# A change to a kernel

A Trainium2 kernel in raw Bass. Each change is traced through the code before it is run; then its result is given, and at the end why.

## The inputs

From the reference program:

~~~python
D_MODEL = 2048
BATCH = 1
SEQ = 256
DEPTH = 1
N_Q_HEADS = 16
N_KV_HEADS = 4
Q_GROUP = N_Q_HEADS // N_KV_HEADS
HEAD_DIM = 128
WINDOW = 128
BLOCK = 128
ATTN_WIDTH = N_Q_HEADS * HEAD_DIM
KV_WIDTH = N_KV_HEADS * HEAD_DIM
SSM_WIDTH = D_MODEL // 2
SSM_GROUP = 16
SSM_GROUPS = SSM_WIDTH // SSM_GROUP
SSM_STATE = 64
DT_MIN = 1e-3
DT_MAX = 1e-1
PEER_HEADS = 8
N_KEYS = 128
N_EXPERTS = N_KEYS * N_KEYS
PEER_QDIM = 256
PEER_HALF = PEER_QDIM // 2
PEER_TOPK = 16
PEER_TOKEN_BLOCK = 128
RMS_EPS = 1e-6
IN_WIDTH = ATTN_WIDTH + 2 * KV_WIDTH + SSM_WIDTH + 2 * D_MODEL
IN_SPLITS = (ATTN_WIDTH, ATTN_WIDTH + KV_WIDTH, ATTN_WIDTH + 2 * KV_WIDTH,
             ATTN_WIDTH + 2 * KV_WIDTH + SSM_WIDTH,
             ATTN_WIDTH + 2 * KV_WIDTH + SSM_WIDTH + D_MODEL)
MIX_WIDTH = D_MODEL
ATTN_WIDTH_2 = MIX_WIDTH // 2
REC_WIDTH = MIX_WIDTH - ATTN_WIDTH_2
N_ATTN_HEADS = 8
V_HEAD_DIM = ATTN_WIDTH_2 // N_ATTN_HEADS
QK_NOPE_DIM = 128
QK_ROPE_DIM = 64
Q_BLOCK = 128
def setup_inputs(seed=0):
    out = dict(first_inputs(seed))
    for name, value in second_inputs(seed + 1).items():
        if name != "x":
            out[name + "_2"] = value
    return out
def setup_inputs(seed=0):
    import zlib
    import numpy as np
    out = dict(_drawn_inputs(seed))
    spreads = {}
    factors = {'mix_norm_g': 3.569,
     'q_norm_g': 6.414,
     'k_norm_g': 6.442,
     'attn_sink': 3.943,
     'ssm_a_re': 64.0,
     'q_norm_g_2': 2.703,
     'k_head_norm_g_2': 2.68,
     'b_rgate_2': 6.192,
     'b_igate_2': 2.901,
     'ffn_norm_g_2': 7.547,
     'ssm_b_re': 2.902,
     'ssm_b_im': 2.893,
     'ssm_c_re': 2.805,
     'ssm_c_im': 2.923,
     'ffn_norm_g': 4.398,
     'conv_b_2': 3.257,
     'attn_out_norm_g_2': 2.903,
     'rec_out_norm_g_2': 2.909}
    for name, (base, spread) in spreads.items():
        noise = np.random.default_rng([zlib.crc32(name.encode()), seed]).standard_normal(out[name].shape)
        drawn = base * np.exp(spread * noise) if base else spread * noise
        out[name] = __import__('jax').numpy.asarray(drawn.astype(out[name].dtype))
    for name, factor in factors.items():
        out[name] = (out[name] * factor).astype(out[name].dtype)
    return out
~~~

## The kernel

This version passes the check below. Parts that the changes do not touch are left out, as marked.

~~~python
from contextlib import ExitStack
import numpy as np
import concourse.bass as bass
from concourse import mybir
F32 = mybir.dt.float32
I32 = mybir.dt.int32
U32 = mybir.dt.uint32
ALU = mybir.AluOpType
ACT = mybir.ActivationFunctionType
AX = mybir.AxisListType.X
ds = bass.ds
P = 128
T = 256
NT = T // P
# ... lines 15 to 27 left out
PAIRS = 4
NKEY, TOPK, PH = 128, 16, 8
UNITS = NT * PH
TOK_G = P // TOPK
GRP = P // TOK_G
RING = 8
GATHERS = 2 * UNITS * TOPK
DENSE = 32
SKIP = 32768
Q_LORA, KV_LORA, ROPE, NH2 = 512, 256, 64, 8
NOPE = 128
QKD = NOPE + ROPE
W_C = Q_LORA + KV_LORA + ROPE
REC = 1024
CONV = 4
LRU_C = 8.0
ROPE_THETA = 10000.0
PI_A, PI_B = 6.28125, 0.0019340515136718750
PI_C = float(2 * np.pi - PI_A - PI_B)
R_U, R_QKV, R_GATE, R_GLU, R_AO, R_WO, R_PQ = 0, 1, 4, 8, 10, 12, 14
R_IN2, R_MID, R_WO2, R_PQ2 = 16, 19, 20, 22
B_U, B_QKV, B_GLU, B_AO, B_WO, B_PQ = 0, 1, 8, 12, 14, 16
B_IN2, B_UQ, B_WO2, B_PQ2 = 20, 23, 27, 31
BC = 128
CHUNKS = 2 * PH
QUERY_SLOTS = (0, 1, 2, 3, 6, 7)
MORE_USES = (1, 1, 1, 1, -2, -2, 0, 0)
def uses(b, r):
    return r + MORE_USES[b] if isinstance(r, int) and r >= R_IN2 else r
def query_slot(i, r_pq):
    b = QUERY_SLOTS[i % 6]
    return b, uses(b, r_pq) + i // 6
class Steps:
    def __init__(self, eng, sem):
        self.eng, self.sem, self.n = eng, sem, 0
    def add(self, ins):
        ins.then_inc(self.sem, 1)
        self.n += 1
        return self.n
    def wait(self, upto=None):
        upto = self.n if upto is None else upto
        if upto:
            self.eng.wait_ge(self.sem, upto)
    def link(self, ins):
        self.add(ins)
        self.wait()
    def clear(self):
        self.wait()
        self.eng.sem_clear(self.sem)
        self.n = 0
def down_place(u, k):
    return TOPK + (u - 1) * 2 * TOPK + 2 * k + 1 if u else k
def up_place(u, g):
    return TOPK + u * 2 * TOPK + 2 * g if u < UNITS - 1 else GATHERS - TOPK + g
def quarter_at(n):
# ... lines 83 to 93 stand in the diff
    return min(max(n - FIRST_UP, 0) * 4 // 3, 4 * DENSE)
def two_blocks(nc, a, out):
    ctx = ExitStack()
    with ctx:
        def sb(name, cols, dt=F32):
            return ctx.enter_context(nc.sbuf_tensor(name, [P, cols], dt))
        def sem(name):
            return ctx.enter_context(nc.semaphore(name))
        wring = sb("wring", SLOTS * SLOT)
        big = sb("big", SLOTS * SLOT)
        xs = sb("xs", NT * D)
        hs = sb("hs", NT * D)
        ht = sb("ht", KD * T)
        sc = sb("sc", 7168)
        cn = sb("cn", 912)
        wslot = wring[:, :].rearrange("p (s c) -> p s c", s=SLOTS)
        gslot = big[:, :].rearrange("p (s c) -> p s c", s=SLOTS)
        x = xs[:, :].rearrange("p (t c) -> p t c", t=NT)
        h = hs[:, :].rearrange("p (t c) -> p t c", t=NT)
        hT = ht[:, :].rearrange("p (k n) -> p k n", k=KD)
        uT = hs[:, 0:2048].rearrange("p (k n) -> p k n", k=SSM_K)
        yT = hs[:, 2048:4096].rearrange("p (k n) -> p k n", k=SSM_K)
        proj = big[:, 0:14336].rearrange("p (t c) -> p t c", t=NT)
        C_K, C_V, C_GA, C_GB = 2048, 2560, 3072, 5120
        ident = cn[:, 0:128]
        iota_t = cn[:, 128:384]
        mask_b = cn[:, 384:386]
        mask_c = cn[:, 416:544]
        quarter = cn[:, 544:546]
        nslope = cn[:, 546:562]
        sink = cn[:, 562:578]
        nsink = cn[:, 578:594]
        ssm_d = cn[:, 594:602]
        stat = cn[:, 602:634]
        iota16 = cn[:, 128:144]
        ones_c = cn[:, 636:637]
        par = cn[:, 640:752]
        tok_mod = cn[:, 752:760]
        tok_div = cn[:, 760:776]
        col_mask = cn[:, 776:904].rearrange("p (r c) -> p r c", r=4)
        row_a = cn[:, 904:912]
        psum = [ctx.enter_context(nc.psum_tensor(f"bank{i}", [P, 512], F32)) for i in range(8)]
        dense_bank = psum[0:4]
        tb = psum[4:6]
        mb = psum[6:8]
        x_loaded = sem("x_loaded")
        small_loaded = sem("small_loaded")
        wfull = [sem(f"wfull{b}") for b in range(SLOTS)]
        wused = [sem(f"wused{b}") for b in range(SLOTS)]
        pair_evac = [sem(f"pair_evac{g}") for g in range(2)]
        consts_ready = sem("consts_ready")
        gain_loaded = sem("gain_loaded")
        msq_ready = sem("msq_ready")
        rms_ready = sem("rms_ready")
        h_ready = sem("h_ready")
# ... lines 149 to 220 left out
        sel_ready = sem("selections_ready")
        hot_ready = sem("one_hots_ready")
        hot_mm = sem("dense_gates_multiplied")
        gate_copied = sem("dense_gates_copied")
        gate_done = sem("dense_gates_done")
        gate_evac = sem("dense_gates_evacuated")
# ... lines 227 to 268 left out
        def cut(base, sizes):
            at, res = base, []
# ... lines 271 to 324 left out
        w_blocks = sub(rBL).rearrange("p (b g c) -> p b g c", b=2, g=GRP)
# ... lines 326 to 471 left out
        def _(pool):
# ... lines 473 to 478 left out
            st.add(pool.affine_select(out=ident, in_=ident, compare_op=ALU.not_equal, fill=1.0, base=0,
                                      pattern=[[-1, P]], channel_multiplier=1))
            st.link(pool.iota(iota_t, pattern=[[1, T]], base=0, channel_multiplier=0,
# ... lines 482 to 502 left out
            st.link(pool.iota(dist, pattern=[[P, NT], [-1, T]], base=0, channel_multiplier=1,
# ... lines 504 to 506 left out
            for sign in (1, -1):
                st.link(pool.affine_select(out=dist, in_=dist, compare_op=ALU.is_ge, fill=HUGE, base=WINDOW,
                                           pattern=[[-sign * P, NT], [sign, T]], channel_multiplier=-sign))
            pool.sem_inc(dist_ready, 1)
            def slot_free(layer, m):
# ... lines 512 to 518 left out
                if m < TOPK:
                    pool.wait_ge(dots_done, layer * UNITS * TOPK + m + 1)
                elif m >= GATHERS - TOPK:
                    pool.wait_ge(up_used, layer * UNITS * GRP + m - (GATHERS - TOPK) + (UNITS - 1) * GRP + 1)
                elif (m - TOPK) % 2 == 0:
                    pool.wait_ge(up_used, layer * UNITS * GRP + (m - TOPK) // 2 + 1)
                else:
                    pool.wait_ge(dots_done, layer * UNITS * TOPK + TOPK + (m - TOPK) // 2 + 1)
# ... lines 527 to 532 left out
            def popularity_constants(layer):
# ... lines 534 to 536 left out
                st.link(pool.iota(chan, pattern=[[0, 1]], base=0, channel_multiplier=1,
                                  allow_small_or_imprecise_dtypes=True))
                st.link(pool.affine_select(out=below, in_=below, compare_op=ALU.is_gt, fill=0.0, base=0,
                                           pattern=[[-1, P]], channel_multiplier=1))
                pool.sem_inc(pop_const, 1)
            def gathers(layer, down, up):
                base = layer * UNITS
                for u in range(UNITS + 1):
                    for k in range(TOPK):
                        if u:
                            if k == 0:
                                pool.wait_ge(stage_t_ready, base + u)
                            i = (u - 1) * GRP + k
                            fetch(layer, up_place(u - 1, k), up, u_idx[:, i:i + 1])
                        if u < UNITS:
                            if k == 0:
                                pool.wait_ge(stage_ready, base + u + 1)
                            i = u * TOPK + k
# ... lines 555 to 565 left out
            for lo in (0, 2 * P):
                st.link(pool.affine_select(out=causal[:, lo:lo + P], in_=causal[:, lo:lo + P], compare_op=ALU.is_ge,
                                           fill=-HUGE, base=0, pattern=[[-1, P]], channel_multiplier=1))
# ... lines 569 to 572 left out
        def _(pe):
# ... lines 574 to 775 left out
            def turn_early(n):
                pe.wait_ge(spread_ready, n + 1)
                pe.matmul(tb[0][:, 256:256 + GRP], sub(rCA)[:, 0:P], tok_div, start=True, stop=True).then_inc(turned, 1)
            def query_chunk(layer, r_pq, b_pq, i):
# ... lines 780 to 782 left out
                for part in range(4):
# ... lines 784 to 791 left out
                        turn_keys(layer, part)
                    elif part == 0:
                        key_scores(layer, b_pq, i - 1)
                    elif (i, part) == (6, 1):
                        pe.wait_ge(keys_evac, 4 * layer + 4)
                        pe.wait_ge(pop_const, layer + 1)
                        sum_squares(layer, 0)
                    elif (i, part) == (8, 2):
                        sum_squares(layer, 1)
                    elif (i, part) == (9, 1):
                        turn_sums(layer)
                    elif (i, part) == (9, 3):
                        list_product(layer)
                    elif i in (11, 13) and part == 2:
                        turn_early(layer * UNITS + i // 2 - 5)
            def peer_scores(layer, r_pq, b_pq):
                transpose_tiles(h, h_ready, 2 + 4 * layer)
                pe.wait_ge(tb_evac, batches[0])
                for i in range(CHUNKS):
                    query_chunk(layer, r_pq, b_pq, i)
                key_scores(layer, b_pq, CHUNKS - 1)
                pe.wait_ge(sk_evac, CHUNKS * (layer + 1))
            def down_quarter(layer, i):
                r, part = divmod(i, 4)
                bank = dense_out[r // 2 % 2]
                if part == 0:
                    pe.wait_ge(sdn_full[r % 2], 16 * (layer * (DENSE // 2) + r // 2 + 1))
                    if r % 2 == 0 and r >= 4:
                        pe.wait_ge(dd_evac, layer * (DENSE // 2) + r // 2 - 1)
                for k in range(4 * part, 4 * part + 4):
                    mm = pe.matmul(bank[:, (r % 2) * T:(r % 2 + 1) * T], sdn[:, r % 2, k * P:(k + 1) * P], hT[:, k, :],
                                   start=(k == 0), stop=(k == KD - 1), skip_group_check=True)
                if part == 3:
                    mm.then_inc(sdn_used, 1)
            def up_part(layer, i):
                c, r = divmod(i, DENSE)
                m = i // 4
                if i == 0:
                    pe.wait_ge(dd_evac, (layer + 1) * (DENSE // 2))
                    pe.wait_ge(gate_evac, (layer + 1) * GRP)
                if r == 0 and c:
                    pe.wait_ge(du_evac, 8 * layer + 2 * c)
                if r % 4 == 0:
                    pe.wait_ge(sup_full[m % 2], 64 * (layer * (DENSE // 2) + m // 2 + 1))
                for t in range(NT):
                    mm = pe.matmul(dense_out[t][:, :], dense_w[:, r, t * P:(t + 1) * P], sup[:, m % 2, r % 4, :],
                                   start=(r == 0), stop=(r == DENSE - 1))
                if r % 4 == 3:
                    mm.then_inc(sup_used, 1)
            def turn_indices(n):
                pe.wait_ge(spread_ready, n + 1)
                pe.matmul(turn_bank[:, 0:GRP], sub(rCA)[:, 0:P], tok_div, start=True, stop=True).then_inc(turned, 1)
            def turn_weights(n):
                pe.wait_ge(wrep_ready, n + 1)
                pe.matmul(turn_bank[:, GRP:2 * GRP], sub(rWR), tok_div, start=True, stop=True).then_inc(v_done, 1)
# ... lines 847 to 853 stand in the diff
            def dense_gates(layer, hb):
                n, bank = layer * NT * GATE_N + hb, dense_out[hb // 2 % 2]
                pe.wait_ge(hot_ready, 2 * n + 2)
                if hb == 0:
                    pe.wait_ge(dd_evac, (layer + 1) * (DENSE // 2))
                if hb % GATE_N == 0:
                    pe.wait_ge(sel_ready, 2 * (layer * NT + hb // GATE_N + 1))
                if hb % 2 == 0 and n >= 4:
                    pe.wait_ge(gate_copied, n // 2 - 1)
                for j in range(GATE_T):
                    q, col = j % 4, (hb % 2 * 2 + j // 4) * P
                    mm = pe.matmul(bank[32 * q:32 * q + 32, col:col + P], hot_a[:, j, :], hot_b[:, j, :], start=True,
                                   stop=True, skip_group_check=True)
                mm.then_inc(hot_mm, 1)
            def turn_gates(layer, b):
                n = layer * GRP + b
# ... lines 870 to 877 stand in the diff
            def row_sums(layer, u, g):
                m, j = up_place(u, g), g // 4
                if g == 0:
                    pe.wait_ge(stat_ready, layer * UNITS + u + 1)
                if u == PH and g % 4 == 0:
                    pe.wait_ge(acc_used, 32 * layer + 4 * (j + 1))
                pe.wait_ge(row_full[m % RING], 16 * (layer * (GATHERS // RING) + m // RING + 1))
                for q in range(4):
                    mm = pe.matmul(acc_bank[j][32 * q:32 * q + 32, :], w_blocks[:, u % 2, g, :],
                                   gslot[:, m % RING, q * 512:(q + 1) * 512], start=(u % PH == 0 and g % 4 == 0),
                                   stop=(u % PH == PH - 1 and g % 4 == 3), skip_group_check=True)
# ... lines 889 to 899 stand in the diff
                        if u and g == 0:
                            turn_weights(base + u - 1)
                        if gate_batch_at(n - 1) is not None and gate_batch_at(n - 1) % 2:
                            turn_gates(layer, gate_batch_at(n - 1) // 2)
                        if gate_batch_at(n) is not None:
# ... lines 905 to 912 stand in the diff
                            down_quarter(layer, i)
                        for i in range(up_part_at(n), up_part_at(n + 1)):
                            up_part(layer, i)
            peer_scores(0, R_PQ, B_PQ)
            expert_products(0)
            def lru_gates():
                pe.wait_ge(gates_loaded, 32)
                pe.wait_ge(xc_ready, 1)
                for hh in range(NH2):
                    if hh >= 2:
                        pe.wait_ge(gate_act, 2 * (hh - 1))
                    for g in range(2):
                        mm = pe.matmul(mb[hh % 2][:, g * T:(g + 1) * T], w_gates[:, g, hh, :], xcT[:, hh, :],
                                       start=(g == 0), stop=True, skip_group_check=True)
                    mm.then_inc(gate_mm, 1)
            pe.wait_ge(par_loaded, 16 * 7)
            pe.transpose(mb[0][:, 0:80], par_rows, ident[0:80, 0:80]).then_inc(par_t, 1)
            transpose_tiles(h, h_ready, 4)
            pe.wait_ge(tb_evac, batches[0])
            for b in range(SLOTS):
                dense_slot(b, R_IN2, hT, 2 * B_IN2, w_cols=512 if b < 4 else W_C - 512)
            for b in range(SLOTS):
                dense_slot_T(b, R_IN2 + 1, hT, 2 * (B_IN2 + 1))
            for b in range(SLOTS):
                if b == 4:
                    lru_gates()
                dense_slot_T(b, R_IN2 + 2, hT, 2 * (B_IN2 + 2))
            pe.wait_ge(c_ready, 1)
            for t in range(NT):
                for n_tr, lo in ((4, 0), (2, 4)):
                    n = batches[0]
                    pe.wait_ge(tb_evac, n - 1)
                    for j in range(n_tr):
                        tr = pe.transpose(tb[n % 2][:, j * P:(j + 1) * P],
                                          c2[:, t, (lo + j) * P:(lo + j + 1) * P], ident)
                    tr.then_inc(tb_filled, 1)
                    batches[0] += 1
            pe.wait_ge(tb_evac, batches[0])
            for b in range(7):
                pair = b % 2
                pe.wait_ge(pair_evac[pair], 2 * (B_UQ + b // 2))
                pe.wait_ge(wfull[b], 16 * (uses(b, R_MID) + 1))
                lo, kt = (0, 4) if b < 3 else (4, 2)
                for k in range(kt):
                    for t in range(NT):
                        mm = pe.matmul(dense_bank[2 * pair + t][:, :], cT[:, lo + k, t * P:(t + 1) * P],
                                       wslot[:, b, k * 512:(k + 1) * 512], start=(k == 0), stop=(k == kt - 1))
                mm.then_inc(wused[b], 1)
            pe.sem_inc(wused[7], 1)
            def branch_sums(sq, n):
                pe.wait_ge(sq_ready, n)
                for t in range(NT):
                    for k in range(8):
                        mm = pe.matmul(mb[0][:, t:t + 1], k3(sq)[:, k, t * P:(t + 1) * P], ones_c,
                                       start=(k == 0), stop=(k == 7), skip_group_check=True)
# ... lines 968 to 1018 left out
        def _(act):
# ... lines 1020 to 1111 left out
                act.activation(v_sb, proj[:, :, ds(j * HD + C_V, HD)], ACT.Copy).then_inc(qk_copied, 1)
                act.wait_ge(qk_msq, j + 1)
                act.activation(sm[:, 10:20], sm[:, 0:10], ACT.Sqrt).then_inc(qk_rms, 1)
                for t in range(NT):
                    act.wait_ge(qk_t, j * 3 + t + 1)
                    act.activation(qkT[:, 0:GQ, t * P:(t + 1) * P], q_bank[t][:, :].rearrange("p (j n) -> p j n", j=GQ),
                                   ACT.Copy).then_inc(qk_tevac, 1)
                act.wait_ge(qk_t, j * 3 + 3)
                act.activation(qkT[:, GQ, :], k_bank[:, 0:T], ACT.Copy).then_inc(qk_tevac, 1)
                def exps(u):
                    nmax = nmax_u[u % NB]
                    act.wait_ge(nmax_ready, j * UA + u + 3)
                    act.activation(prob[:, u % NB, :], prob[:, u % NB, :], ACT.Exp, bias=nmax,
                                   accum_out=sum_u[u % NB]).then_inc(p_exp, 1)
                    act.activation(sink_u[u % NB], sink[:, ds(j * GQ + u % GQ, 1)], ACT.Exp,
                                   bias=nmax).then_inc(p_exp, 1)
                exps(0)
                for u in range(UA):
                    if u + 1 < UA:
                        exps(u + 1)
                    act.wait_ge(pt_done, j * UA + u + 1)
                    act.wait_ge(o_done, j * UA + u + 1)
                    act.activation(probT[:, u % 2].rearrange("p k n -> p (k n)"),
                                   pt_bank[:, 0:T], ACT.Copy).then_inc(pt_evac, 1)
                act.wait_ge(wused[4 * g + 3], r + 1)
                act.wait_ge(glu_used, used)
                for t in range(NT):
                    act.activation(glu_sg[:, t, :], dense_bank[2 + t][:, :], ACT.Sigmoid).then_inc(pair_evac[1], 1)
            with act.Fori(0, NKV // 2) as i:
                for g in range(2):
                    attention_head(i * 2 + g, g, i + R_GLU, i * 4 + g * 2 + 2)
            gate_sigmoid(C_GA)
            evac_tiles()
            def peer_soft(u, b):
                act.wait_ge(topk_v, u + 1)
                act.activation(sub(rGT)[:, b * TOPK:(b + 1) * TOPK], sub(rTP)[:, b * TOPK:(b + 1) * TOPK], ACT.Exp,
                               bias=sub(rSS)[:, b:b + 1], accum_out=sub(rSS)[:, 2 + b:3 + b]).then_inc(topk_e, 1)
            def peer_head(layer, g, keys, r_pq, gain_after):
                act.wait_ge(x_ready, gain_after)
                act.dma_start(gain, g.partition_broadcast(P)).then_inc(gain_loaded, 16)
                for s in range(2):
                    act.dma_start(key_n[:, :, s, :], keys[s].rearrange("h k d -> k h d")).then_inc(keys_loaded, 16)
                norm_rms(1 + 2 * layer)
                evac_tiles()
                for n in range(4):
                    act.wait_ge(keys_t, 4 * layer + n + 1)
                    act.activation(keyT[n // 2][:, n % 2 * 4:n % 2 * 4 + 4, :].rearrange("p j c -> p (j c)"),
                                   tb[n % 2][:, :], ACT.Copy).then_inc(keys_evac, 1)
                for i in range(CHUNKS):
                    b, r = query_slot(i, r_pq)
                    act.wait_ge(wused[b], r + 1)
                    if i >= 3:
                        act.wait_ge(sk_done, CHUNKS * layer + i - 2)
                    act.activation(pqT[:, i % 3, :], dense_bank[i % 4][:, 0:T], ACT.Copy).then_inc(
                        pair_evac[i % 4 // 2], 1)
# ... lines 1167 to 1175 stand in the diff
                               ACT.Gelu).then_inc(dd_evac, 1)
            def second_one_hots(layer, hb):
                n = layer * NT * GATE_N + hb
                t, c = hb // GATE_N, hb % GATE_N * GATE_T
                if hb % GATE_N == 0:
                    act.wait_ge(sel_ready, 2 * (layer * NT + t + 1))
                if n:
                    act.wait_ge(hot_mm, n)
                i2, gate, minus = ([row[:, c + i:c + i + 1] for i in range(GATE_T)]
                                   for row in (selT[:, t, 1], selT[:, t, 2], tok_sel[:, t, 0]))
                for i in range(GATE_T):
                    ins = act.activation(hot_b[:, i, :], iota_t[:, 0:P], ACT.Abs, scale=-1.0, bias=i2[i])
                st.link(ins)
                for i in range(GATE_T):
                    ins = act.activation(hot_b[:, i, :], hot_b[:, i, :], ACT.Relu, scale=minus[i], bias=gate[i])
                ins.then_inc(hot_ready, 1)
            def copy_gates(layer, b):
                n = layer * GRP + b
                act.wait_ge(hot_mm, 2 * n + 2)
                if n:
                    act.wait_ge(gate_done, n)
                act.activation(gate_sb, dense_out[b % 2][:, :], ACT.Copy).then_inc(gate_copied, 1)
            def row_gelu(n, b):
                act.wait_ge(dots_done, (n + 1) * TOPK)
                act.activation(sub(rGE)[:, b * TOPK:(b + 1) * TOPK], sub(rAC)[:, b * TOPK:(b + 1) * TOPK],
                               ACT.Gelu).then_inc(gelu_ready, 1)
            def peer_units(layer):
# ... lines 1203 to 1210 stand in the diff
                        if gate_batch_at(n) is not None and gate_batch_at(n) % 2:
                            copy_gates(layer, gate_batch_at(n) // 2)
                        if gate_batch_at(n + 1) is not None:
                            second_one_hots(layer, gate_batch_at(n + 1))
                    row_gelu(base + u, u % 2)
            peer_head(0, a["ffn_norm_g"][0], (a["peer_sub_keys_1"][0], a["peer_sub_keys_2"][0]), R_PQ, 8)
            peer_units(0)
            act.wait_ge(x_ready, 16)
            act.dma_start(gain, a["mix_norm_g_2"][0].partition_broadcast(P)).then_inc(gain_loaded, 16)
            rows = 0
            for name in ("conv_w_2", "conv_b_2", "b_rgate_2", "b_igate_2", "lru_lambda_2", "attn_out_norm_g_2",
                         "rec_out_norm_g_2"):
                src = (a[name][0].rearrange("j (k p) -> (j k) p", p=P) if name == "conv_w_2"
                       else a[name][0].rearrange("(k p) -> k p", p=P))
                n = src.shape[0]
                act.dma_start(par_rows[rows:rows + n, :], src).then_inc(par_loaded, 16)
                rows += n
            for dst, name in ((g_cq, "q_norm_g_2"), (g_ckv, "kv_norm_g_2"), (g_qh, "q_head_norm_g_2"),
                              (g_kh, "k_head_norm_g_2")):
                act.dma_start(dst, a[name][0].partition_broadcast(P)).then_inc(rope_loaded, 16)
            act.dma_start(pos_i, a["positions_2"][0].rearrange("(t p) -> p t", p=P),
                          allow_slow_non_contiguous=True).then_inc(rope_loaded, 16)
            norm_rms(2)
            evac_tiles()
            for g, name in enumerate(("w_rgate_2", "w_igate_2")):
                act.dma_start(w_gates[:, g], a[name][0].rearrange("h i j -> i h j")).then_inc(gates_loaded, 16)
            act.wait_ge(ang_ready, 1)
            act.activation(trig, ang, ACT.Sin, scale=TWO_PI_BELOW).then_inc(trig_ready, 1)
            act.wait_ge(par_ready, 1)
            act.activation(lp[:, 0:8], lam, ACT.Abs).then_inc(lam_act, 1)
            act.wait_ge(lam_act, 1)
            act.activation(lp[:, 8:16], lp[:, 0:8], ACT.Exp, scale=-1.0).then_inc(lam_act, 1)
            for g in range(2):
                n = 512 if g == 0 else W_C - 512
                dense_evac(R_IN2, g, c2, g * 512, n)
            act.wait_ge(c_msq, 1)
            act.activation(stat[:, 20:24], stat[:, 16:20], ACT.Sqrt).then_inc(c_rms, 1)
            def evac_T(r, g, dst):
                act.wait_ge(wused[4 * g + 3], uses(4 * g + 3, r) + 1)
                for c in range(2):
                    act.activation(dst[:, 4 * g + 2 * c:4 * g + 2 * c + 2, :],
                                   dense_bank[2 * g + c][:, :].rearrange("p (k n) -> p k n", k=2),
                                   ACT.Copy).then_inc(pair_evac[g], 1)
            evac_T(R_IN2 + 1, 0, xrT)
            evac_T(R_IN2 + 1, 1, xrT)
            evac_T(R_IN2 + 2, 0, ygT)
            for hh in range(NH2):
                act.wait_ge(gate_mm, hh + 1)
                for g, (dst, bias) in enumerate(((rr_g, b_rg), (ii_g, b_ig))):
                    act.activation(k3(dst)[:, hh, :], mb[hh % 2][:, g * T:(g + 1) * T], ACT.Sigmoid,
                                   bias=bias[:, hh:hh + 1]).then_inc(gate_act, 1)
            act.wait_ge(lam_dve, 1)
            act.wait_ge(gate_act, 16)
            for hh in range(NH2):
                act.activation(k3(th_g)[:, hh, :], k3(rr_g)[:, hh, :], ACT.Tanh,
# ... lines 1266 to 1337 left out
        def _(v):
# ... lines 1339 to 1473 left out
            st.add(v.tensor_reduce(row_a, ident.rearrange("p (i k) -> p i k", k=TOPK), AX, ALU.add))
# ... lines 1475 to 1608 left out
            def choose_pairs(u):
                val, cand = sub(rV), sub(rCA)
                b = u % 2
                c3 = cand.rearrange("p (a b) -> p a b", a=TOPK)
                st.link(v.tensor_tensor(c3, val[:, 0:16].unsqueeze(2).broadcast_to([P, 16, 16]),
                                        val[:, 16:32].unsqueeze(1).broadcast_to([P, 16, 16]), ALU.add))
                top = sub(rTP)[:, b * TOPK:(b + 1) * TOPK]
# ... lines 1616 to 1622 left out
            def decode(unit, u):
                b, t, hd = u % 2, u // PH, u % PH
                iu, p2, pos = usub(rIU), usub(rP2), usub(rPU)
                cols = slice(hd * TOPK, (hd + 1) * TOPK)
                mine = slice(u * TOPK, (u + 1) * TOPK)
# ... lines 1628 to 1631 left out
                for s in range(2):
                    hot = sub((rW2, rCB)[s]).rearrange("p (a b) -> p a b", a=TOPK)
# ... lines 1634 to 1641 left out
                match = sc[:, rW2[0]:rCA[1]].rearrange("p (k r) -> p k r", k=TOPK)
                st.link(v.tensor_tensor(match, tok_sel[:, t, 0, cols].unsqueeze(2).broadcast_to([P, TOPK, DENSE]),
                                        dense_keys.unsqueeze(1).broadcast_to([P, TOPK, DENSE]), ALU.is_equal))
# ... lines 1645 to 1647 left out
                v.tensor_tensor(sub(rCA)[:, 0:P].rearrange("p (i k) -> p i k", i=TOK_G),
                                sub(rIM).unsqueeze(1).broadcast_to([P, TOK_G, TOPK]),
                                tok_mod.unsqueeze(2).broadcast_to([P, TOK_G, TOPK]),
                                ALU.mult).then_inc(spread_ready, 1)
                v.wait_ge(topk_e, unit + 1)
                st.link(v.reciprocal(sub(rSS)[:, 4 + b:5 + b], sub(rSS)[:, 2 + b:3 + b]))
                gate = tok_sel[:, t, 2, cols]
                st.link(v.tensor_scalar(gate, sub(rGT)[:, b * TOPK:(b + 1) * TOPK], sub(rSS)[:, 4 + b:5 + b], None,
                                        ALU.mult))
                st.link(v.tensor_scalar(sub(rFL), sub(rFL), -1.0, 1.0, ALU.mult, ALU.add))
                st.link(v.tensor_tensor(gate_m[:, mine], sub(rFL), gate, ALU.mult))
            def collect(unit, u):
                v.wait_ge(turned, unit + 1)
                rows = tb[0][:, 256:256 + GRP] if u < 2 else turn_bank[:, 0:GRP]
                v.tensor_copy(u_idx[:, u * GRP:(u + 1) * GRP], rows).then_inc(stage_t_ready, 1)
            def row_dot(layer, u, k):
                m, n = down_place(u, k), (layer * UNITS + u) * TOPK + k
                if n:
                    v.wait_ge(dots_done, n)
                v.wait_ge(row_full[m % RING], 16 * (layer * (GATHERS // RING) + m // RING + 1))
                i = u % 2 * TOPK + k
                v.tensor_tensor_reduce(dot_out, gslot[:, m % RING, :], h[:, u // PH, :], 1.0, 0.0, ALU.mult, ALU.add,
                                       sub(rAC)[:, i:i + 1]).then_inc(dots_done, 1)
            def spread_weights(n, u):
                b = u % 2
                v.wait_ge(gelu_ready, n + 1)
                st.link(v.tensor_tensor(sub(rWT), gate_m[:, u * TOPK:(u + 1) * TOPK],
                                        sub(rGE)[:, b * TOPK:(b + 1) * TOPK], ALU.mult))
                v.tensor_tensor(sub(rWR).rearrange("p (i k) -> p i k", i=TOK_G),
                                sub(rWT).unsqueeze(1).broadcast_to([P, TOK_G, TOPK]),
                                tok_mod.unsqueeze(2).broadcast_to([P, TOK_G, TOPK]),
                                ALU.mult).then_inc(wrep_ready, 1)
            def weight_blocks(n, u):
                if n >= 2:
                    v.wait_ge(up_used, (n - 1) * GRP)
                v.wait_ge(v_done, n + 1)
                v.tensor_tensor(
                    w_blocks[:, u % 2].rearrange("p (q r) c -> p q r c", q=4),
                    turn_bank[:, GRP:2 * GRP].rearrange("p (q r) -> p q r", q=4).unsqueeze(3)
                    .broadcast_to([P, 4, 4, 32]),
                    col_mask.unsqueeze(1).broadcast_to([P, 4, 4, 32]), ALU.mult).then_inc(stat_ready, 1)
            def add_row_sums(layer, t, j):
                rows = slice(32 * j, 32 * j + 32)
                v.wait_ge(up_used, (layer * UNITS + t * PH + PH - 1) * GRP + 4 * j + 4)
                for q in range(4):
                    xc = x[rows, t, q * 512:(q + 1) * 512]
                    v.tensor_tensor(xc, acc_bank[j][32 * q:32 * q + 32, :], xc, ALU.add).then_inc(acc_used, 1)
                v.wait_ge(acc_used, 4 * (layer * 8 + t * 4 + j + 1))
                v.sem_inc(x_rows, 4)
            def add_dense(layer, c):
                v.wait_ge(sup_used, layer * DENSE + (c + 1) * (DENSE // 4))
                for t in range(NT):
                    xc = x[:, t, c * 512:(c + 1) * 512]
                    v.tensor_tensor(xc, dense_out[t][:, :], xc, ALU.add).then_inc(du_evac, 1)
                v.wait_ge(du_evac, 8 * layer + 2 * c + 2)
                v.sem_inc(x_dense, 2)
            def take_selections(layer, t):
                v.wait_ge(sel_done, layer * NT + t + 1)
                v.tensor_scalar(tok_sel[:, t, 0, :], gate_bank[:, 2 * P:3 * P], -1.0, None, ALU.mult).then_inc(sel_ready, 1)
                v.tensor_copy(selT[:, t].rearrange("p a n -> p (a n)"), gate_bank[:, 0:3 * P]).then_inc(sel_ready, 1)
            def first_one_hots(layer, hb):
                n = layer * NT * GATE_N + hb
                t, c = hb // GATE_N, hb % GATE_N * GATE_T
                if n:
                    v.wait_ge(hot_mm, n)
                v.tensor_tensor(hot_a, selT[:, t, 0, c:c + GATE_T].unsqueeze(2).broadcast_to([P, GATE_T, DENSE]),
                                dense_keys.unsqueeze(1).broadcast_to([P, GATE_T, DENSE]),
                                ALU.is_equal).then_inc(hot_ready, 1)
            def take_gates(layer, b):
                v.wait_ge(gate_done, layer * GRP + b + 1)
                if b == 0:
                    v.wait_ge(dd_evac, (layer + 1) * (DENSE // 2))
                w = dense_w[:, :, b * 16:(b + 1) * 16].rearrange("p r n -> p n r")
                v.tensor_tensor(w, gate_bank[:, 0:16 * DENSE].rearrange("p (n r) -> p n r", r=DENSE), w,
                                ALU.mult).then_inc(gate_evac, 1)
            def peer_units(layer):
                base = layer * UNITS
                v.wait_ge(h_ready, 4 * (layer + 1))
                choose_keys(layer, 0, 0)
                square_scores(layer, 0)
                square_scores(layer, 1)
                rank_keys(layer)
                choose_keys(layer, 0, 1)
                list_keys(layer)
                choose_pairs(0)
                decode(base, 0)
                for s in range(2):
                    choose_keys(layer, 1, s)
                collect(base, 0)
                choose_pairs(1)
                decode(base + 1, 1)
                for u in range(UNITS + 1):
                    for k in range(TOPK):
                        n = u * TOPK + k
                        if u < UNITS:
# ... lines 1743 to 1760 stand in the diff
                        if gate_batch_at(n + 1) is not None:
                            first_one_hots(layer, gate_batch_at(n + 1))
                        if u in (PH, UNITS) and k % 4 == 0 and k:
                            add_row_sums(layer, u // PH - 1, k // 4 - 1)
                        if u == PH + 1 and k == 0:
                            add_row_sums(layer, 0, 3)
                        for c in range(4):
                            if up_part_at(n - 1) < DENSE * (c + 1) <= up_part_at(n):
                                add_dense(layer, c)
                    if u < UNITS:
                        spread_weights(base + u, u)
                    st.clear()
                add_row_sums(layer, 1, 3)
                v.wait_ge(x_rows, 32 * (layer + 1))
                v.wait_ge(x_dense, 8 * (layer + 1))
            norm(1)
            peer_units(0)
            v.sem_inc(x_ready, 8)
            norm(2)
            v.wait_ge(rope_loaded, 16 * 5)
            v.wait_ge(inv_ready, 1)
            st.link(v.tensor_copy(pos_f, pos_i))
            a0, a1, n0 = ang[:, 0], ang[:, 1], rnd[:, 0]
            for t in range(NT):
                st.add(v.tensor_scalar(a0[:, t, :], inv_freq, pos_f[:, t:t + 1], None, ALU.mult))
            st.wait()
            st.link(v.tensor_scalar(n0, a0, float(1 / (2 * np.pi)), None, ALU.mult))
            st.link(v.tensor_scalar(n0, n0, ROUND, -ROUND, ALU.add, ALU.add))
            for part in (PI_A, PI_B, PI_C):
                st.link(v.scalar_tensor_tensor(a0, n0, -part, a0, ALU.mult, ALU.add))
            st.link(v.tensor_scalar(a0, a0, float(1 / (2 * np.pi)), None, ALU.mult))
            st.link(v.tensor_scalar(a1, a0, 0.25, None, ALU.add))
            st.link(v.tensor_scalar(rnd, ang, ROUND, -ROUND, ALU.add, ALU.add))
            v.tensor_tensor(ang, ang, rnd, ALU.subtract).then_inc(ang_ready, 1)
            v.wait_ge(par_t, 1)
            v.tensor_copy(par[:, 0:80], mb[0][:, 0:80]).then_inc(par_ready, 1)
            v.wait_ge(lam_act, 2)
            e_, z_ = lp[:, 8:16], lp[:, 16:24]
            st.link(v.tensor_scalar(z_, e_, 2.0, None, ALU.add))
            st.link(v.reciprocal(z_, z_))
            st.link(v.tensor_tensor(z_, z_, e_, ALU.mult))
            st.link(v.tensor_tensor(lp[:, 0:8], z_, z_, ALU.mult))
            st.link(v.tensor_scalar(neg_c, lp[:, 0:8], 1 / 17, 1 / 15, ALU.mult, ALU.add))
            for odd in (13, 11, 9, 7, 5, 3, 1):
                st.link(v.tensor_tensor(neg_c, neg_c, lp[:, 0:8], ALU.mult))
                st.link(v.tensor_scalar(neg_c, neg_c, 1 / odd, None, ALU.add))
            st.link(v.scalar_tensor_tensor(neg_c, neg_c, 2.0, z_, ALU.mult, ALU.mult))
            st.link(v.tensor_scalar(e_, lam, -1.0, 0.0, ALU.mult, ALU.max))
            st.link(v.tensor_tensor(neg_c, neg_c, e_, ALU.add))
            v.tensor_scalar(neg_c, neg_c, -LRU_C, None, ALU.mult).then_inc(lam_dve, 1)
            for g in range(2):
                v.wait_ge(pair_evac[g], 2 * B_IN2 + 2)
            junk = big[:, 12928:13440]
            for t in range(NT):
# ... lines 1815 to 1992 left out
~~~

## The check

Each version is built for the chip and then run in the instruction-level simulator with its race detector on. The run must end, and the outputs must be finite and agree with the reference within bounds. A version can fail by a data race, a semaphore race, a deadlock, NaN or inf, wrong values, a read of memory that it has not written, or a refusal by the build. The simulator fills memory that was never written with NaN and refuses most reads of bytes that still belong to an earlier tile. The race detector takes semaphore waits and drains, with what follows from them, as order. Queue order serves between TensorE's matmuls and transposes, except in the row-tile case below; on another engine it does not order a compute instruction's write after an earlier compute instruction's read, whatever the distance. It also counts as data races, when nothing orders them, two engines on one PSUM bank and 32-partition quadrant, reads included; two matmuls from different row tiles of one tiling mode into one bank and quadrant; and two Pool instructions in which different Q7 cores both read or both write the same 16 partitions, the cores being counted from each operand's start partition. A wait on an engine's compute instruction covers its earlier compute instructions. Most reads of SBUF or PSUM bytes last written under another tensor's name are refused, padding included.

## Change 1, to the kernel above

~~~diff
--- before.py
+++ after.py
@@ -83,11 +83,11 @@
     return min(4 + max(n - TOPK, 0) * 3 // 2, 4 * DENSE)
 def turned_at(n):
     u, g = divmod(n, GRP)
-    return 2 * u + 2 + g // 8 if u and g % 8 == 7 and 2 * u + 2 + g // 8 < UNITS else None
+    return 2 * u + g // 8 if u and g % 8 == 7 and 2 * u + g // 8 < UNITS else None
 GATE_T = 8
 GATE_N = P // GATE_T
-GATE_AT = {101 + 2 * i: i for i in range(GATE_N)} | {133 + 2 * i: GATE_N + i for i in range(GATE_N)}
-FIRST_UP = 165
+GATE_AT = {101 + 2 * i: i for i in range(GATE_N)} | {136 + 2 * i: GATE_N + i for i in range(GATE_N)}
+FIRST_UP = 169
 def gate_batch_at(n):
     return GATE_AT.get(n)
 def up_part_at(n):
@@ -847,7 +847,7 @@
             def turn_selections(layer, t):
                 pe.wait_ge(stage_t_ready, layer * UNITS + (t + 1) * PH)
                 if t:
-                    pe.wait_ge(gate_evac, layer * GRP + 4)
+                    pe.wait_ge(gate_evac, layer * GRP + GRP // 2)
                 for j in range(3):
                     tr = pe.transpose(gate_bank[:, j * P:(j + 1) * P], tok_sel[:, t, j, :], ident)
                 tr.then_inc(sel_done, 1)
@@ -870,8 +870,6 @@
                 pe.wait_ge(gate_copied, n + 1)
                 if n:
                     pe.wait_ge(gate_evac, n)
-                if b == 4:
-                    pe.wait_ge(sel_ready, 2 * (layer * NT + 2))
                 for j in range(4):
                     tr = pe.transpose(gate_bank[:, j * P:(j + 1) * P], gate_sb[:, j * P:(j + 1) * P], ident)
                 tr.then_inc(gate_done, 1)
@@ -889,11 +887,9 @@
                 mm.then_inc(up_used, 1)
             def expert_products(layer):
                 base = layer * UNITS
-                turn_indices(base + 2)
                 pe.wait_ge(stage_t_ready, base + 2)
                 for i in range(quarter_at(0)):
                     down_quarter(layer, i)
-                turn_indices(base + 3)
                 for u in range(UNITS + 1):
                     for g in range(GRP):
                         n = u * GRP + g
@@ -905,8 +901,8 @@
                             dense_gates(layer, gate_batch_at(n))
                         if turned_at(n) is not None:
                             turn_indices(base + turned_at(n))
-                        if n in (84, 118):
-                            turn_selections(layer, int(n == 118))
+                        if n in (84, 134):
+                            turn_selections(layer, int(n == 134))
                         if u:
                             row_sums(layer, u - 1, g)
                         for i in range(quarter_at(n), quarter_at(n + 1)):
@@ -1167,9 +1163,8 @@
                     act.wait_ge(sk_done, CHUNKS * layer + i + 1)
                     act.activation(score_of[:, :, i % PH, i // PH, :],
                                    mb[i % 2][:, 0:T].rearrange("p (t c) -> p t c", t=NT), ACT.Copy).then_inc(sk_evac, 1)
-                    if i in (9, 10, 12):
-                        u = {9: 0, 10: 1, 12: 2}[i]
-                        peer_soft(layer * UNITS + u, u % 2)
+                    if i in (9, 10):
+                        peer_soft(layer * UNITS + i - 9, i - 9)
             def dense_gelu(layer, p):
                 act.wait_ge(sdn_used, layer * DENSE + 2 * p + 2)
                 act.activation(dense_w[:, 2 * p:2 * p + 2, :].rearrange("p r n -> p (r n)"), dense_out[p % 2][:, :],
@@ -1203,8 +1198,8 @@
                 base = layer * UNITS
                 for u in range(UNITS):
                     for k in range(TOPK):
-                        n, ahead = u * TOPK + k, 2 * u + 2 + k // 8
-                        if k % 8 == 4 and 3 <= ahead < UNITS:
+                        n, ahead = u * TOPK + k, 2 * u + k // 8
+                        if k % 8 == 4 and u and ahead < UNITS:
                             peer_soft(base + ahead, ahead % 2)
                         for p in range(max(quarter_at(n - 2), 0) // 8, max(quarter_at(n - 1), 0) // 8):
                             dense_gelu(layer, p)
@@ -1743,18 +1738,20 @@
                             row_dot(layer, u, k)
                         if u and k == 0:
                             weight_blocks(base + u - 1, u - 1)
-                        ahead, part = 2 * u + 2 + k // 8, k % 8
-                        if part == 4 and ahead - 1 < UNITS:
+                        ahead, part = 2 * u + k // 8, k % 8
+                        if n == 4:
+                            collect(base + 1, 1)
+                        if part == 4 and 3 <= ahead <= UNITS:
                             collect(base + ahead - 1, ahead - 1)
-                        if ahead < UNITS:
+                        if u and ahead < UNITS:
                             if part in (0, 2):
                                 choose_keys(layer, ahead, part // 2)
                             elif part == 4:
                                 choose_pairs(ahead)
                             elif part == 6:
                                 decode(base + ahead, ahead)
-                        if n in (85, 119):
-                            take_selections(layer, int(n == 119))
+                        if n in (85, 135):
+                            take_selections(layer, int(n == 135))
                         hb = gate_batch_at(n - 2)
                         if hb is not None and hb % (16 // GATE_T) == 16 // GATE_T - 1:
                             take_gates(layer, hb // (16 // GATE_T))
~~~

### Trace

1. The diff, in order.
 - `turned_at`: index turns move to `2 * u + g // 8`.
 - `GATE_AT`: batches 16 to 31 move from 133+2i to 136+2i. `FIRST_UP` goes from 165 to 169.
 - `turn_selections`: the `gate_evac` wait for t=1 goes from 4 to `GRP // 2` = 8.
 - `turn_gates`: the `sel_ready` wait at b == 4 goes.
 - `expert_products`: `turn_indices(base + 2)` and `(base + 3)` before the loop go, and the second selection turn moves from n=118 to n=134.
 - ACT: `peer_soft` for unit 2 leaves `peer_head`; in `peer_units`, `ahead = 2u + k//8` from u=1.
 - DVE: the same shift of `choose_keys`, `choose_pairs`, `decode` and `collect`; `collect(base + 1, 1)` at n=4; `take_selections(1)` moves from 119 to 135.

2. Unit coverage, with GRP = TOPK = UNITS = 16. DVE: u=1 handles units 2 and 3, u=2 handles 4 and 5, u=7 handles 14 and 15. `collect(1)` is at n=4. `collect(2)` is at u=1, k=12 (ahead 3), `collect(3)` at u=2, k=4, and `collect(15)` at u=8, k=4, n=132 (ahead 16). Ahead 2 is excluded by `3 <= ahead`, so unit 1 is not collected twice. ACT `peer_soft`: 0 and 1 in the head, then 2 at u=1, k=4 up to 15 at u=7, k=12. PE turns: early 0 and 1 (i=11 and 13), then 2 at n=23 up to 15 at n=127. Every unit comes once and in order, so the counts of `turned`, `topk_v` and `topk_e` agree.

3. Can the removed pre-loop turns uncover an access to `tb[0]`? They waited `spread_ready`, which covered DVE's read in `collect(1)`. The kept `pe.wait_ge(stage_t_ready, base + 2)` needs `collect(1)` itself, so DVE's bank reads up to there are covered. ACT's score copies are covered by the `sk_evac` wait ending `peer_scores`. Closed.

4. Can that wait deadlock? `collect(1)` at n=4 needs row dots 0 to 4. These need the gathers of unit 0, which need `stage_ready` from `decode(0)` and free ring slots. It also needs `turned` 2 from `turn_early(1)`, which PE issues at chunk 13, before the wait. ACT at chunk 10 waits for `choose_pairs(1)`, which follows `collect(0)` and so `turn_early(0)` at chunk 11. Chunk 11 uses bank 3, last evacuated for chunk 7, so PE gets there. No cycle.

5. Does `turn_bank` collide between PE and DVE? In u=1: `weight_blocks(0)` reads at k=0. `turn_indices(2)` at g=7 waits `spread_ready` 3, from `decode(2)` at k=6, after that read. `collect(2)` reads at k=12 under `turned` 3. `turn_indices(3)` at g=15 waits `decode(3)` at k=14, after `collect(2)`. `turn_weights(1)` waits `wrep_ready` 2, later still on DVE. `weight_blocks(1)` waits `v_done` 2, which covers turn 3. In u=7 the pattern repeats with 14 and 15. At u=8, `weight_blocks(7)` waits `v_done` 8, whose multiply PE issues after turn 15 (n=127), and `collect(15)` waits `turned` 16. Ordered.

6. Do the gathers starve? Up rows of unit 2 are fetched at u=3 and need `collect(2)`, done in DVE's u=1. Down rows of unit 2 need `decode(2)`, at DVE u=1, k=6; of the gathered rows that DVE point needs only those of units 0 and 1, already issued ahead of it. Unit 15 is decoded at n=126, long before u=15. It closes.

7. First selection turn, n=84: it waits `stage_t_ready` 8, from `collect(7)` at u=4, k=4, n=68. Second, n=134: it waits 16, from `collect(15)` at n=132, after `decode(15)` has written `tok_sel`. `gate_bank`: batch 15 is at n=131, `turn_gates(7)` at 132, `take_gates(7)` at 133 raises `gate_evac` to 8, and PE waits for 8 before overwriting. Right.

8. The removed `sel_ready` wait at b == 4: is DVE's read of `gate_bank` in `take_selections(1)` still ordered before the next PE write there? That write is `turn_gates(8)`, at n=139 (batch 17 is at 138). Before it PE ran `dense_gates` for hb=16, whose `hb % GATE_N == 0` branch waits `sel_ready` 4. Both DVE reads have completed by then. Closed.

9. Up products: the last gate batch is at 166, `turn_gates(15)` at 167, `take_gates(15)` at 168, and `up_part(0)` at 169 waits `gate_evac` 16. 128 parts at 4/3 per step reach 128 at n=265, below 271, so `add_dense(3)` is issued. It agrees.

10. DVE at n=135, neighbour by neighbour. u=8, k=7: `row_dot`, then nothing for part 7 and ahead 16. Next comes `take_selections(1)`: wait `sel_done` 2, `tensor_scalar` into `tok_sel[:, 1, 0, :]`, `tensor_copy` into `selT[:, 1]` with `.then_inc(sel_ready, 1)`. Next, `gate_batch_at(133)` is None under the new table, so no `take_gates`. Next, `gate_batch_at(136)` is 16, so `first_one_hots(layer, 16)` is issued in this same trip.

11. What does that call wait on? It has only `if n: v.wait_ge(hot_mm, n)` with n=16. It then reads `selT[:, 1, 0, 0:8]`, which the `tensor_copy` directly before it wrote. Can `hot_mm` 16 cover the copy? Its sixteenth increment is batch 15, issued by PE at n=131, before `turn_selections(1)` at 134 even starts; so it does not. `sel_ready` is awaited by ACT in `second_one_hots` and by PE in `dense_gates`, not by DVE here. The copy uses plain `then_inc`, not `st.link`.

12. Did anything cover this before? Old: the selections were taken at 119 and first read at n=132. In between, each `row_dot` waited `dots_done` of a dot later than the copy, which covers it. For t=0 that still holds: 85 to 100. For t=1 the distance is now zero instructions. The Trainium skill on VectorE says the DRAIN does not make a same-engine read-after-write safe, and reports stale tails when no semaphore intervenes. So the pair is unordered on every schedule.

13. Forecast: units, banks and gate counts agree. The fault is the read of `selT[:, 1, 0]` at n=135, right behind its write on VectorE with no wait. It is met in layer 0 on every schedule, and the race detector should report it before any value is compared.

Verdict before the run: it fails with a data race (chance of passing: 5 in 100).

### Result

The version failed with a data race.

~~~text
RaceCondition: Single-core race (core 0)
READ(sc) without proper synchronization with prior op WRITE(sc) which is DVE instruction #2192, but this READ is only synchronized with DVE instructions through #2188.
Prior Instruction I-23844 : DVE TensorCopy out=[dt.float32@sc_set+3176:[[7168, 128], [1, 384]]] in=[dt.float32@bank7_set:[[512, 128], [1, 384]]]  update:S[selections_ready]++1
Current Instruction I-23846 : DVE TensorTensor wait:S[dense_gates_multiplied]>=16 out=[dt.float32@wring_set+9216:[[16384, 128], [1, 256]]] in=[dt.float32@sc_set+3176:[[7168, 128], [1, 8], [0, 32]], dt.float32@sc_set+7053:[[7168, 128], [0, 8], [1, 32]]] op=AluOpType.is_equal  update:S[one_hots_ready]++1
~~~

## Trying a fix

Steps 10 to 12 found it: #2192 is the `selections_ready` copy into `selT[:, 1]`; I-23846 is `first_one_hots` for batch 16. Its wait, `dense_gates_multiplied` >= 16, orders DVE only through #2188. The moved selection, 119 to 135, needs a DVE wait for `sel_ready` 4.

~~~diff
--- before.py
+++ after.py
@@ -1706,4 +1706,6 @@
                 if n:
                     v.wait_ge(hot_mm, n)
+                if hb % GATE_N == 0:
+                    v.wait_ge(sel_ready, 2 * (layer * NT + t + 1))
                 v.tensor_tensor(hot_a, selT[:, t, 0, c:c + GATE_T].unsqueeze(2).broadcast_to([P, GATE_T, DENSE]),
                                 dense_keys.unsqueeze(1).broadcast_to([P, GATE_T, DENSE]),
~~~

For batch 16 in layer 0 the wait asks for 4, two increments per selection, so both writes of `take_selections(1)` have completed before `selT` is read. Both are already issued on VectorE, and their `sel_done` 2 comes from PE at n=134, which needs no batch 16, so no cycle appears. Batch 0 gets the same protection with count 2. The remaining risk is a later fault that this race hid, perhaps in a left-out line; the printed counts agree. Chance of passing: 90 in 100.

The patched version passed the check.

The pass confirms that the added wait closes this race and that no further fault shows in the simulator; the patched version was not run on a chip. It cures the fault and keeps the whole shift. Batch 0's wait is redundant, since the row dots from n=87 on already order that copy. One correction to the cause: "orders DVE only through #2188" is the limit of all the read's order; `hot_mm` 16 alone reaches only batch 15's `first_one_hots` at n=130.

## Why change 1 failed

The deciding rule is the Trainium skill's on VectorE, applied here by the race detector: the DRAIN does not make a same-engine read-after-write safe without a semaphore. Before the change, `dots_done` waits of the row dots from n=121 on covered the copy. The skill's measured stale reads are a `[P,1]` statistic and a write's tail; this read takes the first 8 of 384 columns, so harm on a chip is possible but not run.

The trace in hindsight. Steps 10 and 11 decided it: same-trip write and read, with `hot_mm` 16 coming from batch 15.

Step 12 is false in "each `row_dot` waited `dots_done` of a dot later than the copy": the dot at n=120 waits for `dots_done` 120, whose last dot is n=119, issued before the copy; the cover begins at n=121. The same slip is in "For t=0 that still holds": the dot at n=86 waits only for the dot at n=85, and the row dots' cover begins at n=87. The conclusion stands.

Steps 4 and 6 lean on left-out lines for `stage_ready` and the ring. The patched version adds only the wait to the failing one, so its pass settles, for the simulator, that the shifted turns, the removed `sel_ready` wait and the gathers neither race nor deadlock there.

To carry over. When a schedule change brings a VectorE consumer closer to its VectorE producer, check that a drain or a wait still stands between the two, the consumer's own wait included, that shows the producer complete: a wait on the increment of the producer or of a later VectorE compute instruction, or on another engine's increment that itself follows from one. Here the earlier cover came from waits of other work between them, such as the row dots' `dots_done`.
